# A change to a kernel

A Trainium2 kernel in Tile for eight cores. Each change is traced through the code before it is run; then its result is given, and at the end why.

## The inputs

From the reference program:

~~~python
D_MODEL = 2048
BATCH = 1
SEQ = 256
DEPTH = 2
CHUNK = 64
EPS = 1e-6
NEG_INF = -1e30
RET_HEADS = 8
RET_DK = D_MODEL // 16
RET_DV = D_MODEL // 16
RET_QK = RET_HEADS * RET_DK
RET_WIDTH = RET_HEADS * RET_DV
ROPE_BASE = 10000.0
POOL_WIDTH = D_MODEL - RET_WIDTH
POOL_WINDOWS = (2, 4, 8, 16)
POOL_GROUPS = len(POOL_WINDOWS)
POOL_GROUP_DIM = POOL_WIDTH // POOL_GROUPS
ATTN_HEADS = 32
KV_HEADS = 4
HEAD_DIM = D_MODEL // ATTN_HEADS
WINDOW = 128
WINDOW_CHUNKS = WINDOW // CHUNK
D_FF = 4 * D_MODEL
EVEN_IN = 2 * RET_QK + 2 * RET_WIDTH + POOL_WIDTH
ODD_IN = (ATTN_HEADS + 2 * KV_HEADS) * HEAD_DIM
N_EVEN = (DEPTH + 1) // 2
N_ODD = DEPTH // 2
kernel_name = "hybrid_retention_pool_swa_trunk"
_drawn_inputs = setup_float32
def setup_float32(seed: int = 0) -> dict:
    key = jax.random.key(0)
    ks = jax.random.split(key, 16)
    f32 = jnp.float32
    nrm = lambda k, shape, scale: (jax.random.normal(k, shape, f32) * scale)
    return {
        "x": nrm(ks[0], (BATCH, SEQ, D_MODEL), 1.0),
        "mix_norm": 1.0 + nrm(ks[1], (DEPTH, D_MODEL), 0.05),
        "mlp_norm": 1.0 + nrm(ks[2], (DEPTH, D_MODEL), 0.05),
        "w1": nrm(ks[3], (DEPTH, D_MODEL, D_FF), D_MODEL ** -0.5),
        "w2": nrm(ks[4], (DEPTH, D_FF, D_MODEL), D_FF ** -0.5),
        "rp_w_in": nrm(ks[5], (N_EVEN, D_MODEL, EVEN_IN), D_MODEL ** -0.5),
        "pool_w": nrm(ks[6], (N_EVEN, POOL_GROUPS, POOL_GROUP_DIM, POOL_GROUP_DIM), POOL_GROUP_DIM ** -0.5),
        "pool_scale": 1.0 + nrm(ks[7], (N_EVEN, POOL_WIDTH), 0.1),
        "rp_w_out": nrm(ks[8], (N_EVEN, D_MODEL, D_MODEL), D_MODEL ** -0.5),
        "attn_w_qkv": nrm(ks[9], (N_ODD, D_MODEL, ODD_IN), D_MODEL ** -0.5),
        "attn_b_qkv": nrm(ks[10], (N_ODD, ODD_IN), 0.02),
        "attn_sinks": nrm(ks[11], (N_ODD, ATTN_HEADS), 0.5),
        "attn_w_o": nrm(ks[12], (N_ODD, D_MODEL, D_MODEL), D_MODEL ** -0.5),
        "attn_b_o": nrm(ks[13], (N_ODD, D_MODEL), 0.02),
        "final_norm": 1.0 + nrm(ks[14], (D_MODEL,), 0.05),
    }
def setup_float32(seed=0):
    import zlib
    import numpy as np
    out = dict(_drawn_inputs(seed))
    spreads = {}
    factors = {'attn_b_qkv': 5.333, 'attn_sinks': 8.0, 'attn_b_o': 4.639}
    for name, (base, spread) in spreads.items():
        noise = np.random.default_rng([zlib.crc32(name.encode()), seed]).standard_normal(out[name].shape)
        drawn = base * np.exp(spread * noise) if base else spread * noise
        out[name] = __import__('jax').numpy.asarray(drawn.astype(out[name].dtype))
    for name, factor in factors.items():
        out[name] = (out[name] * factor).astype(out[name].dtype)
    return out
def setup_inputs():
    return {k: jnp.asarray(v).astype(jnp.bfloat16) for k, v in setup_float32(0).items()}
~~~

## The kernel

This version passes the check below. Parts that the changes do not touch are left out, as marked.

~~~python
import numpy as np
import ml_dtypes
from concourse import bass, mybir
BF, F32 = mybir.dt.bfloat16, mybir.dt.float32
ALU, ACTF = mybir.AluOpType, mybir.ActivationFunctionType
AX = mybir.AxisListType
PE = mybir.EngineType.PE
G8 = [list(range(8))]
EPS = 1e-6
A8 = ("core_a", "core_b", "hbm")
def input_shard_spec():
    return {
        "w1": (None, None, A8),
        "w2": (None, A8, None),
        "rp_w_out": (None, None, A8),
        "attn_w_o": (None, None, A8),
        "pool_w": (None, ("core_a", "core_b"), None, "hbm"),
        "pool_scale": (None, A8),
        "mlp_norm": (None, A8),
        "final_norm": (A8,),
        "attn_b_o": (None, A8),
        "attn_sinks": (None, A8),
    }
def _tables():
    per = np.zeros((8, 128, 5, 128), np.float64)
    j = np.arange(128)
    for r in range(8):
        g = 1.0 - 2.0 ** (-5.0 - r)
        same = (j[:, None] // 64) <= (j[None, :] // 64)
        per[r, :, 0] = np.where(same, g ** np.abs(j[:, None] - j[None, :]), 0.0) * 128 ** -0.5
        per[r, :, 1] = g ** (128.0 + j[None, :] - j[:, None]) * 128 ** -0.5
        w = (2, 4, 8, 16)[r // 2]
        s, t = np.arange(256)[:, None], np.arange(256)[None, :]
        pm = np.where((s <= t) & (s > t - w), 1.0 / np.minimum(t + 1, w), 0.0) - (s == t)
        per[r, :, 2] = pm[:128, :128]
        per[r, :, 3] = pm[:128, 128:]
        per[r, :, 4] = pm[128:, 128:]
    half = 64
    inv = 10000.0 ** (-np.arange(half) / half)
    ang = np.arange(256)[None, :] * inv[:, None]
    cos = np.concatenate([np.cos(ang), np.cos(ang)], 0)
    sin = np.concatenate([-np.sin(ang), np.sin(ang)], 0)
    com = np.concatenate([np.eye(128), cos, sin], 1)
    return per.astype(ml_dtypes.bfloat16), com.astype(ml_dtypes.bfloat16)
def kernel(tc, ins, outs):
    nc = tc.nc
    out = outs[0]
    per_np, com_np = _tables()
    per_d, com_d = nc.inline_tensor(per_np, "percore_tab"), nc.inline_tensor(com_np, "common_tab")
    pid = nc.sync.partition_id()
    V, S, T, P = nc.vector, nc.scalar, nc.tensor, nc.gpsimd
    with (
        tc.sbuf_pool(name="wt", bufs=1) as wt,
        tc.sbuf_pool(name="sb", bufs=1) as sb,
        tc.psum_pool(name="ps", bufs=1) as ps,
    ):
        def acc():
            return ps.tile([128, 512], F32, name="acc", bufs=5)
        def sm():
            return ps.tile([128, 512], F32, name="sm", bufs=3)
        chain, pend, ev = [], [], [None]
        def sync_dep(a, b, why):
            tc.add_manual_dep(
                a.ins, b.ins.name,
                mybir.DependencyInfo(mybir.DependencyClass.Sync, mybir.DependencyReason.DATA),
                reason=why,
            )
        def load(dst, src, paced=True):
            pend.append((dst, src, paced))
        def flush(n, after=None):
            first = True
            while pend and n > 0:
                dst, src, paced = pend.pop(0)
                d = nc.sync.dma_start(out=dst, in_=src)
                if paced:
                    if len(chain) >= 3:
                        sync_dep(d, chain[-3], "pace the weight stream")
                    if after is not None and first:
                        sync_dep(d, after, "let the exchange go first")
                    first = False
                    chain.append(d)
                    n -= 1
        xin = wt.tile([128, 2, 2048], BF, name="shared8k_b")
        com = sb.tile([128, 128 + 512], BF, name="com")
        per = sb.tile([128, 5, 128], BF, name="per")
        vec1 = sb.tile([16, 128], BF, name="vec1")
        vec2 = sb.tile([16, 128], BF, name="vec2")
        bv_bc = sb.tile([128, 64], BF, name="bv_bc")
        sk_bc = sb.tile([128, 4], BF, name="sk_bc")
        fg_bc = sb.tile([128, 256], BF, name="fg_bc")
        bo_row = sb.tile([1, 256], BF, name="bo_row")
        Win = wt.tile([128, 12288], BF, name="shared24k")
        Wqk = Win[:, 0:4096].rearrange("p (s k n) -> p s k n", k=16, s=2)
        Wvg = Win[:, 4096:8192].rearrange("p (s k n) -> p s k n", k=16, s=2)
        Wp = Win[:, 8192:12288].rearrange("p (k n) -> p k n", k=16)
        wi = ins["rp_w_in"][0].rearrange("(k p) n -> p k n", p=128)
        load(com[:, 0:128], com_d[:, 0:128], False)
        load(vec1[:], ins["mix_norm"][0].rearrange("(k p) -> k p", p=128), False)
        load(xin[:, 0], ins["x"][0, 0:128, :], False)
        load(xin[:, 1], ins["x"][0, 128:256, :], False)
        load(Wqk[:, 0], wi[:, :, bass.ds(pid * 128, 128)])
        load(com[:, 128:640], com_d[:, 128:640], False)
        load(Wqk[:, 1], wi[:, :, bass.ds(1024 + pid * 128, 128)])
        load(per[:], per_d[bass.ds(pid, 1)].rearrange("o p a b -> (o p) a b"), False)
        load(Wvg[:, 0], wi[:, :, bass.ds(2048 + pid * 128, 128)])
        load(Wp[:], wi[:, :, bass.ds(4096 + (pid // 2) * 256, 256)])
        Wpl = wt.tile([128, 2, 128], BF, name="Wpl")
        load(Wpl[:], ins["pool_w"][0, 0].rearrange("(c p) n -> p c n", p=128), False)
        load(Wvg[:, 1], wi[:, :, bass.ds(3072 + pid * 128, 128)])
        xs = sb.tile([128, 2, 256], BF, name="xs")
        load(xs[:], ins["x"][0, :, bass.ds(pid * 256, 256)].rearrange("(h p) c -> p h c", p=128), False)
        load(vec2[0:1], ins["pool_scale"][:, :], False)
        two = lambda ap: ap.rearrange("(m p) -> m p", p=128)
        load(vec2[1:5], ins["mlp_norm"].rearrange("l (m p) -> (l m) p", p=128), False)
        load(vec2[5:7], two(ins["mix_norm"][1, bass.ds(pid * 256, 256)]), False)
        load(vec2[7:9], two(ins["attn_b_qkv"][0, bass.ds(pid * 256, 256)]), False)
        load(vec2[9:10, 0:64], ins["attn_b_qkv"][:, bass.ds(2048 + (pid // 2) * 64, 64)], False)
        load(vec2[9:10, 64:128], ins["attn_b_qkv"][:, bass.ds(2048 + (pid // 2) * 64, 64)], False)
        Wo0 = wt.tile([128, 16, 256], BF, name="shared8k")
        for c in range(2):
            load(Wo0[:, 8 * c:8 * c + 8], ins["rp_w_out"][0].rearrange("(k p) n -> p k n", p=128)[:, 8 * c:8 * c + 8])
        def load_w1(l, name):
            W = wt.tile([128, 16, 1024], BF, name=name)
            src = ins["w1"][l].rearrange("(k p) n -> p k n", p=128)
            for c in range(4):
                for b in range(2):
                    load(W[:, 8 * b:8 * b + 8, 256 * c:256 * c + 256], src[:, 8 * b:8 * b + 8, 256 * c:256 * c + 256])
            return W
        W1a = load_w1(0, "W1a")
        load(bv_bc[:], ins["attn_b_qkv"][:, bass.ds(2304 + (pid // 2) * 64, 64)].partition_broadcast(128).rearrange("q o n -> q (o n)"), False)
# ... lines 131 to 133 left out
        W2a = wt.tile([128, 8, 2048], BF, name="W2a")
# ... lines 135 to 137 left out
        Wq = wt.tile([128, 16, 256], BF, name="Wq")
        Wkk = wt.tile([128, 16, 128], BF, name="Wkk")
        Wv = wt.tile([128, 16, 64], BF, name="Wv")
# ... lines 141 to 145 left out
        Wo1 = wt.tile([128, 16, 256], BF, name="shared8k")
# ... lines 147 to 149 left out
        W2b0 = wt.tile([128, 6, 2048], BF, name="shared24k")
        W2b1 = wt.tile([128, 2, 2048], BF, name="shared8k_b")
# ... lines 152 to 154 left out
        W1 = [W1a, W1b]
        ident = com[:, 0:128]
        cosT, sinT = com[:, 128:384], com[:, 384:640]
        ident_f = sb.tile([128, 128], F32, name="ident_f")
        ones_f = sb.tile([128, 128], F32, name="ones_f")
        ones_r = sb.tile([1, 128], BF, name="ones_r")
        mhalf = sb.tile([128, 1], F32, name="mhalf")
        gain0 = sb.tile([128, 16], F32, name="gain0")
        col = sb.tile([128, 16], F32, name="col")
        bvf = sb.tile([128, 64], F32, name="bvf")
        skf = sb.tile([128, 4], F32, name="skf")
        kw = [sb.tile([128, 192], BF, name=f"kw{h}") for h in range(2)]
        vs = [sb.tile([128, 64], BF, name=f"vs{h}") for h in range(2)]
        vn = [sb.tile([128, 64], BF, name=f"vn{h}") for h in range(2)]
        EXf = [sb.tile([128, 8, 130], F32, name=f"EX{h}") for h in range(2)]
        EX = [t[:].bitcast(BF) for t in EXf]
        LB = [sb.tile([128, 2048], BF, name=f"LB{h}") for h in range(2)]
        CAT = [t[:].rearrange("p (r a t) -> p r a t", r=8, a=2) for t in LB]
        YR = [[t[:].rearrange("p (s r t) -> p s r t", s=2, r=8)[:, s] for s in range(2)] for t in LB]
        xres = [sb.tile([128, 256], F32, name=f"xres{h}") for h in range(2)]
        n_sems = 24
        nsem = [0]
        with tc.collective(
            replica_groups=G8,
            shared_outs=[t[:] for t in EXf] + [t[:] for t in LB],
            sems=n_sems,
        ) as cc:
            def bcast(dst, src, **kw):
                s = cc.sems[nsem[0]]
                nsem[0] += 1
                inc = cc.remote_dma_broadcast_einops(dst, src, remote_sem=s, **kw)
                cc.wait_inc(s, inc, acquire=[dst])
            def adv(g, n=None):
                k = 0
                while n is None or k < n:
                    try:
                        next(g)
                    except StopIteration:
                        return False
                    k += 1
                return True
            def xk(h, k):
                return EX[h][:, k // 2, (k % 2) * 128:(k % 2) * 128 + 128]
            def power(dst, src):
                P.tensor_tensor(dst, src, mhalf[:], ALU.pow)
            def stats(ss):
                st = sb.tile([128, 4], F32, name="st", bufs=4)
                V.tensor_scalar(st[:, 3:4], ss, 1.0 / 2048, EPS, ALU.mult, ALU.add)
                V.reciprocal(st[:, 0:1], st[:, 3:4])
                return st
            def stats_rstd(st):
                power(st[:, 1:2], st[:, 3:4])
            def stats_ag(h):
                ss = sb.tile([128, 1], F32, name="ss", bufs=2)
                V.tensor_reduce(ss[:], EXf[h][:, :, 128:130], axis=AX.XY, op=ALU.add)
                return stats(ss[:])
            pxs = [None, None]
            def send_prep(h, s):
                if s == 0:
                    pxs[h] = sb.tile([128, 130], F32, name="px", bufs=2)
                sq = sb.tile([128, 128], BF, name="sq", bufs=2)
                S.activation(sq[:], xres[h][:, 128 * s:128 * s + 128], ACTF.Square, accum_out=pxs[h][:, 128 + s:129 + s])
            def send_T(h, s, g0):
                p = sm()
                T.transpose(p[:, 0:128], xres[h][:, 128 * s:128 * s + 128], ident_f[:])
                dst = pxs[h][:].bitcast(BF)[:, 128 * s:128 * s + 128]
                g = col[:, g0 + s:g0 + s + 1]
                if s == 0:
                    S.activation(dst, p[:, 0:128], ACTF.Copy, scale=g)
                else:
                    ev[0] = V.tensor_scalar(dst, p[:, 0:128], g, None, ALU.mult)
            def send_go(h):
                bcast(EXf[h][:], pxs[h][:], repeat="R p f -> S p R f")
            def warm(n):
                p = sm()
                for _ in range(n):
                    T.matmul(p[:], ident, com[:, 128:640], start=True, stop=True)
            def head():
                V.memset(ones_f[:], 1.0)
                V.memset(ones_r[:], 1.0)
                P.memset(mhalf[:], -0.5)
                P.memset(kw[0][:, 0:64], 0.0)
                P.memset(vs[0][0:64], 0.0)
                p = sm()
                T.transpose(p[:, 0:8].bitcast(BF), vec1[:], ident[0:16, 0:16])
                V.tensor_copy(gain0[:], p[:, 0:8].bitcast(BF))
                V.tensor_copy(ident_f[:], ident)
            st0 = [None, None]
            def xT(h):
                for q in range(2):
                    p = acc()
                    pb = p[:].bitcast(BF)
                    for i in range(8):
                        T.transpose(pb[:, 128 * i:128 * i + 128], xin[:, h, 128 * (8 * q + i):128 * (8 * q + i) + 128], ident)
                    n = 3 - q
                    V.tensor_tensor(
                        EX[h][:, 4 * q:4 * q + n, 0:256].rearrange("p a (b t) -> p a b t", b=2),
                        pb[:, 0:256 * n].rearrange("p (a b t) -> p a b t", a=n, b=2),
                        gain0[:, 8 * q:8 * q + 2 * n].rearrange("p (a b) -> p a b", a=n).unsqueeze(3).broadcast_to([128, n, 2, 128]),
                        ALU.mult,
                    )
                    for i in range(2 * n, 8):
                        k = 8 * q + i
                        S.activation(xk(h, k), pb[:, 128 * i:128 * i + 128], ACTF.Copy, scale=gain0[:, k:k + 1])
            def xstats(h):
                ss = sb.tile([128, 1], F32, name="ss", bufs=2)
                s2 = sb.tile([128, 2], F32, name="s2", bufs=2)
                for i in range(2):
                    junk = sb.tile([128, 8, 128], BF, name="ys", bufs=2)
                    S.activation(junk[:].rearrange("p a t -> p (a t)"), xin[:, h, 1024 * i:1024 * i + 1024], ACTF.Square,
                                 accum_out=s2[:, i:i + 1])
                V.tensor_tensor(ss[:], s2[:, 0:1], s2[:, 1:2], ALU.add)
                st0[h] = st = stats(ss[:])
                stats_rstd(st)
            def xstats_half(h):
                V.tensor_scalar(st0[h][:, 2:3], st0[h][:, 1:2], 0.5, None, ALU.mult)
            def cols():
                p = sm()
                pb = p[:, 0:16].bitcast(BF)
                T.transpose(pb[:, 0:10], vec2[0:10], ident[0:10, 0:10])
                V.tensor_copy(col[:, 0:10], pb[:, 0:10])
            qkp, vgp = [None, None], [None, None]
            kr, vv, pp, gts = [None, None], [None, None], [None, None], [None, None]
            def m0_qk(h, s):
                if s == 0:
                    qkp[h] = acc()
                p = qkp[h]
                for k in range(16):
                    T.matmul(p[:, 128 * s:128 * s + 128], Wqk[:, s, k], xk(h, k), start=(k == 0), stop=(k == 15))
            def m0_rope(h):
                pv = qkp[h][:, 0:256].rearrange("p (s t) -> p s t", s=2)
                a = sb.tile([128, 2, 128], F32, name="f3", bufs=1)
                b = sb.tile([128, 2, 128], F32, name="rot_b", bufs=1)
                tk = slice(128 * h, 128 * h + 128)
                c = cosT[:, tk].unsqueeze(1).broadcast_to([128, 2, 128])
                V.tensor_tensor(a[:], pv, c, ALU.mult)
                for lo, hi in ((0, 64), (64, 0)):
                    V.tensor_tensor(
                        b[lo:lo + 64], pv[hi:hi + 64],
                        sinT[lo:lo + 64, tk].unsqueeze(1).broadcast_to([64, 2, 128]), ALU.mult)
                r = sb.tile([128, 2, 128], BF, name="qkr", bufs=2)
                V.tensor_tensor(r[:], a[:], b[:], ALU.add)
                kr[h] = r
            def m0_v(h):
                p = vgp[h] = acc()
                for k in range(16):
                    T.matmul(p[:, 0:128], xk(h, k), Wvg[:, 0, k], start=(k == 0), stop=(k == 15))
                v = sb.tile([128, 128], BF, name="v0", bufs=2)
                V.tensor_scalar(v[:], p[:, 0:128], st0[h][:, 0:1], None, ALU.mult)
                vv[h] = v
            def m0_p(h):
                p = acc()
                for k in range(16):
                    T.matmul(p[:, 256:512], xk(h, k), Wp[:, k], start=(k == 0), stop=(k == 15))
                pt = sb.tile([128, 256], BF, name="pt", bufs=2)
                S.activation(pt[:], p[:, 256:512], ACTF.Copy, scale=st0[h][:, 1:2])
                pp[h] = pt
            def m0_g(h):
                p = vgp[h]
                for k in range(16):
                    T.matmul(p[:, 128:256], xk(h, k), Wvg[:, 1, k], start=(k == 0), stop=(k == 15))
                th = sb.tile([128, 128], F32, name="th", bufs=2)
                S.activation(th[:], p[:, 128:256], ACTF.Tanh, scale=st0[h][:, 2:3])
                gt = sb.tile([128, 128], F32, name="gt", bufs=2)
                V.scalar_tensor_tensor(gt[:], th[:], 1.0, p[:, 128:256], ALU.add, ALU.mult)
                gts[h] = gt
            cps, ons, dTs = [None, None], [None, None], [None, None]
            def m0_score(h):
                srcs = [(0, 0)] if h == 0 else [(0, 1), (1, 0)]
                p = sm()
                for n, (j, blk) in enumerate(srcs):
                    T.matmul(p[:, 128 * n:128 * n + 128], kr[j][:, 1], kr[h][:, 0], start=True, stop=True)
                sT = []
                for n, (j, blk) in enumerate(srcs):
                    s = sb.tile([128, 128], BF, name="sT", bufs=3)
                    V.tensor_tensor(s[:], p[:, 128 * n:128 * n + 128], per[:, blk], ALU.mult)
                    sT.append((s, j))
                return sT
            def m0_av(h, sT):
                st = st0[h]
                o = sm()
                for n, (s, j) in enumerate(sT):
                    T.matmul(o[:, 0:128], s[:], vv[j][:], start=(n == 0), stop=(n == len(sT) - 1))
                bs = sb.tile([128, 8], F32, name="bs", bufs=2)
                mv = sb.tile([128, 4], F32, name="mv", bufs=2)
                V.bn_stats(bs[:, 0:6], o[:, 0:128])
                V.bn_aggr(mv[:, 0:2], bs[:, 0:6])
                V.tensor_scalar(mv[:, 2:3], mv[:, 1:2], st[:, 0:1], EPS, ALU.mult, ALU.add)
                power(mv[:, 3:4], mv[:, 2:3])
                V.tensor_scalar(mv[:, 2:3], mv[:, 3:4], st[:, 0:1], 0.5, ALU.mult, ALU.mult)
                on = sb.tile([128, 128], F32, name="on", bufs=2)
                V.tensor_scalar(on[:], o[:, 0:128], mv[:, 0:1], mv[:, 2:3], ALU.subtract, ALU.mult)
                ons[h] = on
            def m0_diff(h):
                d = sm()
                psrc = [(0, 2)] if h == 0 else [(0, 3), (1, 4)]
                for c in range(2):
                    for n, (j, blk) in enumerate(psrc):
                        T.matmul(d[:, 128 * c:128 * c + 128], pp[j][:, 128 * c:128 * c + 128], per[:, blk],
                                 start=(n == 0), stop=(n == len(psrc) - 1))
                dT = sb.tile([128, 2, 128], BF, name="dT", bufs=2)
                S.copy(dT[:], d[:, 0:256].rearrange("p (c t) -> p c t", c=2))
                dTs[h] = dT
            def m0_y(h):
                cps[h] = sb.tile([128, 2, 128], BF, name="cp", bufs=2)
                y = sm()
                for c in range(2):
                    T.matmul(y[:, 0:128], Wpl[:, c], dTs[h][:, c], start=(c == 0), stop=(c == 1))
                S.activation(cps[h][:, 1], y[:, 0:128], ACTF.Copy, scale=col[:, 0:1])
            def m0_fin(h):
                rt = sb.tile([128, 128], BF, name="rt", bufs=2)
                V.tensor_tensor(rt[:], ons[h][:], gts[h][:], ALU.mult)
                t = sm()
                tb = t[:, 0:64].bitcast(BF)
                T.transpose(tb, rt[:], ident)
                ev[0] = V.tensor_copy(cps[h][:, 0], tb)
                bcast(CAT[h], cps[h][:], repeat="R p a t -> S p R a t")
# ... lines 372 to 387 left out
            def mlp_up(h, l):
                u = sb.tile([128, 8, 128], BF, name="uT", bufs=2)
                uT[h] = u
                for g in range(4):
# ... lines 392 to 399 left out
                    r = sb.tile([128, 256], BF, name="relu", bufs=2)
# ... lines 401 to 406 left out
            def w2v(l, k, s, g):
                return W2[l](k).rearrange("p (r s c) -> p s r c", r=8, s=2)[:, s, 4 * g:4 * g + 4]
            def evac(ys, g, p, act=False):
                src, dst = p[:].rearrange("p (a t) -> p a t", a=4), ys[:, 4 * g:4 * g + 4]
                ev[0] = S.copy(dst, src) if g == 0 or act else V.tensor_copy(dst, src)
            def down(h, l, act=False):
                for s in range(2):
                    ys = sb.tile([128, 8, 128], BF, name="ys", bufs=2)
# ... lines 415 to 424 left out
            def down_k(h, l):
# ... lines 426 to 432 left out
                for s in range(2):
                    ys = sb.tile([128, 8, 128], BF, name="ys", bufs=2)
# ... lines 435 to 438 left out
            def mlp_acc(h, s, pe):
                c = slice(128 * s, 128 * s + 128)
                if pe:
                    y = sm()[:, 0:128]
                    for R in range(8):
                        T.matmul(y, ident, YR[h][s][:, R], start=(R == 0), stop=(R == 7))
                else:
                    y = sb.tile([128, 128], F32, name="ysum", bufs=2)[:]
                    V.tensor_reduce(y, YR[h][s].rearrange("p r t -> p t r"), axis=AX.X, op=ALU.add)
                V.scalar_tensor_tensor(xres[h][:, c], y, mst[h][:, 0:1], xres[h][:, c], ALU.mult, ALU.add)
            def mlp_sum(h, s, pe=False):
                mlp_acc(h, s, pe)
                send_prep(h, s)
            def mix1_prep():
                P.tensor_copy(Wkk[:, :, 64:128], Wkk[:, :, 0:64])
            qs = [None, None]
            def mix1_in(h):
                st = stats_ag(h)
                stats_rstd(st)
                dg = sb.tile([128, 128], F32, name="dg", bufs=2)
# ... lines 459 to 470 left out
                rb = sb.tile([128, 128], F32, name="rb", bufs=2)
                S.copy(rb[:], rp[:, 0:128])
                z = sb.tile([128, 3, 128], F32, name="f3", bufs=1)
                V.tensor_tensor(z[:], p[:, 0:384].rearrange("p (a t) -> p a t", a=3),
                                rb[:].unsqueeze(1).broadcast_to([128, 3, 128]), ALU.mult)
                q = sb.tile([128, 2, 128], BF, name="q1", bufs=2)
# ... lines 477 to 486 left out
            def mix1_core(h):
# ... lines 488 to 496 left out
                mx = sb.tile([128, 2, 2], F32, name="mx", bufs=1)
                nsk = skf[:].rearrange("p (a t) -> p a t", a=2)
                nm = sb.tile([128, 2, 2], F32, name="nm", bufs=1)
                sd = sb.tile([128, 2, 2], F32, name="sd", bufs=1)
                e = sb.tile([128, 2, 2, 128], BF, name="e1", bufs=1)
                den = sb.tile([128, 2, 2], F32, name="den", bufs=1)
                es = sb.tile([128, 2, 2], F32, name="es", bufs=1)
# ... lines 504 to 526 left out
                pT = sb.tile([128, 2, 2, 128], BF, name="pT", bufs=1)
# ... lines 528 to 537 left out
                cp = sb.tile([128, 2, 128], BF, name="cp", bufs=2)
                ev[0] = V.tensor_copy(cp[:], ov)
                bcast(CAT[h], cp[:], repeat="R p a t -> S p R a t")
            FE = [[t[:].rearrange("p r f -> p (r f)").rearrange("p (s r f) -> p s r f", s=2, r=8)[:, s] for s in range(2)] for t in EXf]
            def fin_sum(h, s, pe=False):
                c = slice(128 * s, 128 * s + 128)
                mlp_acc(h, s, pe)
                px = sb.tile([128, 65], F32, name="pxf", bufs=2)
                sq = sb.tile([128, 128], BF, name="sq", bufs=2)
                S.activation(sq[:], xres[h][:, c], ACTF.Square, accum_out=px[:, 64:65])
                V.tensor_tensor(px[:, 0:64].bitcast(BF), xres[h][:, c], fg_bc[:, c], ALU.mult)
                bcast(FE[h][s], px[:], repeat="R p f -> S p R f")
            def fin_out(h):
                st = fin_st[h]
                V.tensor_reduce(st[:, 1:2], FE[h][1][:, :, 64], axis=AX.X, op=ALU.add)
                V.tensor_scalar(st[:, 3:4], st[:, 1:2], 1.0 / 2048, st[:, 0:1], ALU.mult, ALU.add)
                power(st[:, 2:3], st[:, 3:4])
                fo = wt.tile([128, 2048], BF, name="Wq")
                f8 = fo[:].rearrange("p (r s c) -> p r s c", r=8, s=2)
                for s in range(2):
                    V.tensor_scalar(f8[:, 0:4, s], FE[h][s][:, 0:4, 0:64].bitcast(BF), st[:, 2:3], None, ALU.mult)
                    S.activation(f8[:, 4:8, s], FE[h][s][:, 4:8, 0:64].bitcast(BF), ACTF.Copy, scale=st[:, 2:3])
                for c in range(2):
                    nc.sync.dma_start(out=out[0, 128 * h:128 * h + 128, 1024 * c:1024 * c + 1024], in_=fo[:, 1024 * c:1024 * c + 1024])
            fin_st = [None, None]
            def fin_half(h):
                st = fin_st[h] = sb.tile([128, 4], F32, name="st", bufs=4)
                V.tensor_reduce(st[:, 1:2], FE[h][0][:, :, 64], axis=AX.X, op=ALU.add)
                V.tensor_scalar(st[:, 0:1], st[:, 1:2], 1.0 / 2048, EPS, ALU.mult, ALU.add)
            with tc.manual_schedule(engines={PE, mybir.EngineType.SP, mybir.EngineType.DVE, mybir.EngineType.Activation, mybir.EngineType.Pool}):
                flush(7)
                head()
                xT(0)
                xT(1)
                warm(2)
                m0_qk(0, 0)
                m0_qk(1, 0)
                warm(4)
                m0_qk(0, 1)
                m0_rope(0)
                m0_qk(1, 1)
                m0_rope(1)
                xstats(0)
                xstats(1)
                sT0 = m0_score(0)
                m0_v(0)
                sT1 = m0_score(1)
                m0_v(1)
                xstats_half(0)
                xstats_half(1)
                m0_p(0)
                m0_av(0, sT0)
                m0_p(1)
                m0_av(1, sT1)
                m0_diff(0)
                m0_g(0)
                cols()
                m0_diff(1)
                m0_y(0)
                m0_g(1)
                flush(2)
                m0_fin(0)
                m0_y(1)
                m0_fin(1)
                flush(2, ev[0])
                warm(9)
                k0 = lambda R, s: 8 * s + R
                adv(out_proj(0, Wo0, k0, False))
                for s in range(2):
                    send_T(0, s, 1)
                send_go(0)
                flush(12, ev[0])
                adv(out_proj(1, Wo0, k0, False))
                for s in range(2):
                    send_T(1, s, 1)
                send_go(1)
                warm(2)
                a, b = mlp_up(0, 0), mlp_up(1, 0)
                adv(a)
# ... lines 617 to 700 left out
~~~

## The check

Each version is built for the chip and then run in the instruction-level simulator with its race detector on. The run must end, and the outputs must be finite and agree with the reference within bounds. A version can fail by a data race, a semaphore race, a deadlock, NaN or inf, wrong values, a read of memory that it has not written, or a refusal by the build. The simulator fills memory that was never written with NaN and refuses most reads of bytes that still belong to an earlier tile. Tile gives a tile its slot at its first write; tiles of one tag take their slots in the order in which the code first writes them, while other ready work may be reordered; a deadlock over slots is found when the kernel is built.

## Change 1, to the kernel above

~~~diff
--- before.py
+++ after.py
@@ -1,6 +1,7 @@
 import numpy as np
 import ml_dtypes
 from concourse import bass, mybir
+from concourse.replica_groups import PhysicalAddress, get_dma_mask_from_physical, logical_to_physical_core_id
 BF, F32 = mybir.dt.bfloat16, mybir.dt.float32
 ALU, ACTF = mybir.AluOpType, mybir.ActivationFunctionType
 AX = mybir.AxisListType
@@ -48,6 +49,8 @@
     per_np, com_np = _tables()
     per_d, com_d = nc.inline_tensor(per_np, "percore_tab"), nc.inline_tensor(com_np, "common_tab")
     pid = nc.sync.partition_id()
+    kap = pid % 2
+    kv, ka = nc.vector.partition_id() % 2, nc.scalar.partition_id() % 2
     V, S, T, P = nc.vector, nc.scalar, nc.tensor, nc.gpsimd
     with (
         tc.sbuf_pool(name="wt", bufs=1) as wt,
@@ -80,33 +83,31 @@
                     first = False
                     chain.append(d)
                     n -= 1
-        xin = wt.tile([128, 2, 2048], BF, name="shared8k_b")
+        xin = wt.tile([128, 2, 1024], BF, name="shared8k_b")
         com = sb.tile([128, 128 + 512], BF, name="com")
         per = sb.tile([128, 5, 128], BF, name="per")
-        vec1 = sb.tile([16, 128], BF, name="vec1")
+        vec1 = sb.tile([8, 128], BF, name="vec1")
         vec2 = sb.tile([16, 128], BF, name="vec2")
         bv_bc = sb.tile([128, 64], BF, name="bv_bc")
         sk_bc = sb.tile([128, 4], BF, name="sk_bc")
         fg_bc = sb.tile([128, 256], BF, name="fg_bc")
         bo_row = sb.tile([1, 256], BF, name="bo_row")
-        Win = wt.tile([128, 12288], BF, name="shared24k")
-        Wqk = Win[:, 0:4096].rearrange("p (s k n) -> p s k n", k=16, s=2)
-        Wvg = Win[:, 4096:8192].rearrange("p (s k n) -> p s k n", k=16, s=2)
-        Wp = Win[:, 8192:12288].rearrange("p (k n) -> p k n", k=16)
-        wi = ins["rp_w_in"][0].rearrange("(k p) n -> p k n", p=128)
+        Win = wt.tile([128, 5, 8, 256], BF, name="shared24k")
+        wi = ins["rp_w_in"][0, bass.ds(kap * 1024, 1024)].rearrange("(k p) n -> p k n", p=128)
         load(com[:, 0:128], com_d[:, 0:128], False)
-        load(vec1[:], ins["mix_norm"][0].rearrange("(k p) -> k p", p=128), False)
-        load(xin[:, 0], ins["x"][0, 0:128, :], False)
-        load(xin[:, 1], ins["x"][0, 128:256, :], False)
-        load(Wqk[:, 0], wi[:, :, bass.ds(pid * 128, 128)])
+        load(vec1[:], ins["mix_norm"][0, bass.ds(kap * 1024, 1024)].rearrange("(k p) -> k p", p=128), False)
+        for h in range(2):
+            load(xin[:, h], ins["x"][0, 128 * h:128 * h + 128, bass.ds(kap * 1024, 1024)], False)
+        half = pid // 2
+        load(Win[:, 0], wi[:, :, bass.ds(half * 256, 256)])
         load(com[:, 128:640], com_d[:, 128:640], False)
-        load(Wqk[:, 1], wi[:, :, bass.ds(1024 + pid * 128, 128)])
+        load(Win[:, 1], wi[:, :, bass.ds(1024 + half * 256, 256)])
+        load(Win[:, 2], wi[:, :, bass.ds(2048 + half * 256, 256)])
         load(per[:], per_d[bass.ds(pid, 1)].rearrange("o p a b -> (o p) a b"), False)
-        load(Wvg[:, 0], wi[:, :, bass.ds(2048 + pid * 128, 128)])
-        load(Wp[:], wi[:, :, bass.ds(4096 + (pid // 2) * 256, 256)])
+        load(Win[:, 4], wi[:, :, bass.ds(4096 + half * 256, 256)])
         Wpl = wt.tile([128, 2, 128], BF, name="Wpl")
         load(Wpl[:], ins["pool_w"][0, 0].rearrange("(c p) n -> p c n", p=128), False)
-        load(Wvg[:, 1], wi[:, :, bass.ds(3072 + pid * 128, 128)])
+        load(Win[:, 3], wi[:, :, bass.ds(3072 + half * 256, 256)])
         xs = sb.tile([128, 2, 256], BF, name="xs")
         load(xs[:], ins["x"][0, :, bass.ds(pid * 256, 256)].rearrange("(h p) c -> p h c", p=128), False)
         load(vec2[0:1], ins["pool_scale"][:, :], False)
@@ -171,12 +172,14 @@
         LB = [sb.tile([128, 2048], BF, name=f"LB{h}") for h in range(2)]
         CAT = [t[:].rearrange("p (r a t) -> p r a t", r=8, a=2) for t in LB]
         YR = [[t[:].rearrange("p (s r t) -> p s r t", s=2, r=8)[:, s] for s in range(2)] for t in LB]
+        RX = sb.tile([128, 1540], BF, name="RX")
+        SX = sb.tile([128, 1540], BF, name="SX")
         xres = [sb.tile([128, 256], F32, name=f"xres{h}") for h in range(2)]
-        n_sems = 24
+        n_sems = 28
         nsem = [0]
         with tc.collective(
             replica_groups=G8,
-            shared_outs=[t[:] for t in EXf] + [t[:] for t in LB],
+            shared_outs=[t[:] for t in EXf] + [t[:] for t in LB] + [RX[:]],
             sems=n_sems,
         ) as cc:
             def bcast(dst, src, **kw):
@@ -184,6 +187,19 @@
                 nsem[0] += 1
                 inc = cc.remote_dma_broadcast_einops(dst, src, remote_sem=s, **kw)
                 cc.wait_inc(s, inc, acquire=[dst])
+            def pair_send(pieces):
+                slots = []
+                for _ in pieces:
+                    slots.append(cc.sems[nsem[0]])
+                    nsem[0] += 1
+                for arm in tc.SwitchCoreId([mybir.EngineType.Pool], n=128):
+                    phys = logical_to_physical_core_id(arm.logical ^ 1, arm.node_id_4)
+                    to = PhysicalAddress.from_phys(phys, node_id=arm.node_id_4)
+                    mask = get_dma_mask_from_physical(arm.pa.phys, phys)
+                    for (lo, hi), sl in zip(pieces, slots):
+                        cc.remote_dma(RX[:, lo:hi], SX[:, lo:hi], remote_sem=sl, pid=to.pnc, routing_id=to.rid, dma_engine_mask=mask)
+                for (lo, hi), sl in zip(pieces, slots):
+                    cc.wait_inc(sl, 16, acquire=[RX[:, lo:hi]])
             def adv(g, n=None):
                 k = 0
                 while n is None or k < n:
@@ -229,6 +245,7 @@
                 p = sm()
                 for _ in range(n):
                     T.matmul(p[:], ident, com[:, 128:640], start=True, stop=True)
+            QK, VV, PG = 0, 512, 772
             def head():
                 V.memset(ones_f[:], 1.0)
                 V.memset(ones_r[:], 1.0)
@@ -236,36 +253,37 @@
                 P.memset(kw[0][:, 0:64], 0.0)
                 P.memset(vs[0][0:64], 0.0)
                 p = sm()
-                T.transpose(p[:, 0:8].bitcast(BF), vec1[:], ident[0:16, 0:16])
-                V.tensor_copy(gain0[:], p[:, 0:8].bitcast(BF))
+                T.transpose(p[:, 0:4].bitcast(BF), vec1[:], ident[0:8, 0:8])
+                V.tensor_copy(gain0[:, 0:8], p[:, 0:4].bitcast(BF))
                 V.tensor_copy(ident_f[:], ident)
             st0 = [None, None]
             def xT(h):
-                for q in range(2):
-                    p = acc()
-                    pb = p[:].bitcast(BF)
-                    for i in range(8):
-                        T.transpose(pb[:, 128 * i:128 * i + 128], xin[:, h, 128 * (8 * q + i):128 * (8 * q + i) + 128], ident)
-                    n = 3 - q
-                    V.tensor_tensor(
-                        EX[h][:, 4 * q:4 * q + n, 0:256].rearrange("p a (b t) -> p a b t", b=2),
-                        pb[:, 0:256 * n].rearrange("p (a b t) -> p a b t", a=n, b=2),
-                        gain0[:, 8 * q:8 * q + 2 * n].rearrange("p (a b) -> p a b", a=n).unsqueeze(3).broadcast_to([128, n, 2, 128]),
-                        ALU.mult,
-                    )
-                    for i in range(2 * n, 8):
-                        k = 8 * q + i
-                        S.activation(xk(h, k), pb[:, 128 * i:128 * i + 128], ACTF.Copy, scale=gain0[:, k:k + 1])
+                p = acc()
+                pb = p[:].bitcast(BF)
+                for i in range(8):
+                    T.transpose(pb[:, 128 * i:128 * i + 128], xin[:, h, 128 * i:128 * i + 128], ident)
+                n = 2 + h
+                V.tensor_tensor(
+                    EX[h][:, 0:n, 0:256].rearrange("p a (b t) -> p a b t", b=2),
+                    pb[:, 0:256 * n].rearrange("p (a b t) -> p a b t", a=n, b=2),
+                    gain0[:, 0:2 * n].rearrange("p (a b) -> p a b", a=n).unsqueeze(3).broadcast_to([128, n, 2, 128]),
+                    ALU.mult,
+                )
+                for i in range(2 * n, 8):
+                    S.activation(xk(h, i), pb[:, 128 * i:128 * i + 128], ACTF.Copy, scale=gain0[:, i:i + 1])
+            def ss_col(t, h):
+                return t[:, VV + 130 * h + 128:VV + 130 * h + 130].bitcast(F32)
+            def xsq(h):
+                junk = sb.tile([128, 8, 128], BF, name="ys", bufs=2)
+                S.activation(junk[:].rearrange("p a t -> p (a t)"), xin[:, h], ACTF.Square, accum_out=ss_col(SX, h))
             def xstats(h):
                 ss = sb.tile([128, 1], F32, name="ss", bufs=2)
-                s2 = sb.tile([128, 2], F32, name="s2", bufs=2)
-                for i in range(2):
-                    junk = sb.tile([128, 8, 128], BF, name="ys", bufs=2)
-                    S.activation(junk[:].rearrange("p a t -> p (a t)"), xin[:, h, 1024 * i:1024 * i + 1024], ACTF.Square,
-                                 accum_out=s2[:, i:i + 1])
-                V.tensor_tensor(ss[:], s2[:, 0:1], s2[:, 1:2], ALU.add)
+                V.tensor_tensor(ss[:], ss_col(SX, h), ss_col(RX, h), ALU.add)
                 st0[h] = st = stats(ss[:])
                 stats_rstd(st)
+            def pool_mats():
+                V.tensor_scalar(pm[:, 0:2], per[:, 2:4], st0[0][:, 1:2], None, ALU.mult)
+                V.tensor_scalar(pm[:, 2], per[:, 4], st0[1][:, 1:2], None, ALU.mult)
             def xstats_half(h):
                 V.tensor_scalar(st0[h][:, 2:3], st0[h][:, 1:2], 0.5, None, ALU.mult)
             def cols():
@@ -273,50 +291,73 @@
                 pb = p[:, 0:16].bitcast(BF)
                 T.transpose(pb[:, 0:10], vec2[0:10], ident[0:10, 0:10])
                 V.tensor_copy(col[:, 0:10], pb[:, 0:10])
-            qkp, vgp = [None, None], [None, None]
+            qkp, vp, pgp = [None, None], [None, None], [None, None]
             kr, vv, pp, gts = [None, None], [None, None], [None, None], [None, None]
+            pm = sb.tile([128, 3, 128], BF, name="pm")
+            def head_ds(eng, own):
+                c = kv if eng is V else ka
+                return bass.ds(c * 128 if own else 128 - c * 128, 128)
             def m0_qk(h, s):
                 if s == 0:
                     qkp[h] = acc()
-                p = qkp[h]
-                for k in range(16):
-                    T.matmul(p[:, 128 * s:128 * s + 128], Wqk[:, s, k], xk(h, k), start=(k == 0), stop=(k == 15))
+                for m in range(2):
+                    for k in range(8):
+                        c = 256 * s + 128 * m
+                        T.matmul(qkp[h][:, c:c + 128], Win[:, s, k, 128 * m:128 * m + 128], xk(h, k), start=(k == 0), stop=(k == 7))
+                if s == 1:
+                    S.copy(SX[:, QK + 256 * h:QK + 256 * h + 256].rearrange("p (s t) -> p s t", s=2),
+                           qkp[h][:].rearrange("p (s m) -> p s m", s=2)[:, :, head_ds(S, False)])
+            def m0_v(h):
+                p = vp[h] = acc()
+                for k in range(8):
+                    T.matmul(p[:, 0:256], xk(h, k), Win[:, 2, k], start=(k == 0), stop=(k == 7))
+                c = VV + 130 * h
+                S.copy(SX[:, c:c + 128], p[:, head_ds(S, False)])
+            def m0_p(h):
+                p = pgp[h] = acc()
+                for k in range(8):
+                    T.matmul(p[:, 0:256], xk(h, k), Win[:, 4, k], start=(k == 0), stop=(k == 7))
+            def m0_g(h):
+                p = pgp[h]
+                for k in range(8):
+                    T.matmul(p[:, 256:512], xk(h, k), Win[:, 3, k], start=(k == 0), stop=(k == 7))
+                c = PG + 384 * h
+                S.copy(SX[:, c:c + 256], p[:, 0:256])
+                V.tensor_copy(SX[:, c + 256:c + 384], p[:, 256:512][:, head_ds(V, False)])
             def m0_rope(h):
-                pv = qkp[h][:, 0:256].rearrange("p (s t) -> p s t", s=2)
+                z = sb.tile([128, 2, 128], F32, name="rot_z", bufs=1)
+                V.tensor_tensor(z[:], qkp[h][:].rearrange("p (s m) -> p s m", s=2)[:, :, head_ds(V, True)],
+                                RX[:, QK + 256 * h:QK + 256 * h + 256].rearrange("p (s t) -> p s t", s=2), ALU.add)
                 a = sb.tile([128, 2, 128], F32, name="f3", bufs=1)
                 b = sb.tile([128, 2, 128], F32, name="rot_b", bufs=1)
                 tk = slice(128 * h, 128 * h + 128)
                 c = cosT[:, tk].unsqueeze(1).broadcast_to([128, 2, 128])
-                V.tensor_tensor(a[:], pv, c, ALU.mult)
+                V.tensor_tensor(a[:], z[:], c, ALU.mult)
                 for lo, hi in ((0, 64), (64, 0)):
                     V.tensor_tensor(
-                        b[lo:lo + 64], pv[hi:hi + 64],
-                        sinT[lo:lo + 64, tk].unsqueeze(1).broadcast_to([64, 2, 128]), ALU.mult)
+                        b[lo:lo + 64], z[hi:hi + 64],
+                        sinT[hi:hi + 64, tk].unsqueeze(1).broadcast_to([64, 2, 128]), ALU.mult)
                 r = sb.tile([128, 2, 128], BF, name="qkr", bufs=2)
-                V.tensor_tensor(r[:], a[:], b[:], ALU.add)
+                V.tensor_tensor(r[:], a[:], b[:], ALU.subtract)
                 kr[h] = r
-            def m0_v(h):
-                p = vgp[h] = acc()
-                for k in range(16):
-                    T.matmul(p[:, 0:128], xk(h, k), Wvg[:, 0, k], start=(k == 0), stop=(k == 15))
+            def m0_vsum(h):
                 v = sb.tile([128, 128], BF, name="v0", bufs=2)
-                V.tensor_scalar(v[:], p[:, 0:128], st0[h][:, 0:1], None, ALU.mult)
+                c = VV + 130 * h
+                V.tensor_tensor(v[:], vp[h][:, head_ds(V, True)], RX[:, c:c + 128], ALU.add)
                 vv[h] = v
-            def m0_p(h):
-                p = acc()
-                for k in range(16):
-                    T.matmul(p[:, 256:512], xk(h, k), Wp[:, k], start=(k == 0), stop=(k == 15))
+            def m0_psum(h):
                 pt = sb.tile([128, 256], BF, name="pt", bufs=2)
-                S.activation(pt[:], p[:, 256:512], ACTF.Copy, scale=st0[h][:, 1:2])
+                c = PG + 384 * h
+                V.tensor_tensor(pt[:], pgp[h][:, 0:256], RX[:, c:c + 256], ALU.add)
                 pp[h] = pt
-            def m0_g(h):
-                p = vgp[h]
-                for k in range(16):
-                    T.matmul(p[:, 128:256], xk(h, k), Wvg[:, 1, k], start=(k == 0), stop=(k == 15))
+            def m0_gsum(h):
+                c = PG + 384 * h
+                z = sb.tile([128, 128], F32, name="gz", bufs=2)
+                V.tensor_tensor(z[:], pgp[h][:, 256:512][:, head_ds(V, True)], RX[:, c + 256:c + 384], ALU.add)
                 th = sb.tile([128, 128], F32, name="th", bufs=2)
-                S.activation(th[:], p[:, 128:256], ACTF.Tanh, scale=st0[h][:, 2:3])
+                S.activation(th[:], z[:], ACTF.Tanh, scale=st0[h][:, 2:3])
                 gt = sb.tile([128, 128], F32, name="gt", bufs=2)
-                V.scalar_tensor_tensor(gt[:], th[:], 1.0, p[:, 128:256], ALU.add, ALU.mult)
+                V.scalar_tensor_tensor(gt[:], th[:], 1.0, z[:], ALU.add, ALU.mult)
                 gts[h] = gt
             cps, ons, dTs = [None, None], [None, None], [None, None]
             def m0_score(h):
@@ -327,7 +368,7 @@
                 sT = []
                 for n, (j, blk) in enumerate(srcs):
                     s = sb.tile([128, 128], BF, name="sT", bufs=3)
-                    V.tensor_tensor(s[:], p[:, 128 * n:128 * n + 128], per[:, blk], ALU.mult)
+                    V.scalar_tensor_tensor(s[:], p[:, 128 * n:128 * n + 128], st0[j][:, 0:1], per[:, blk], ALU.mult, ALU.mult)
                     sT.append((s, j))
                 return sT
             def m0_av(h, sT):
@@ -347,10 +388,10 @@
                 ons[h] = on
             def m0_diff(h):
                 d = sm()
-                psrc = [(0, 2)] if h == 0 else [(0, 3), (1, 4)]
+                psrc = [(0, 0)] if h == 0 else [(0, 1), (1, 2)]
                 for c in range(2):
                     for n, (j, blk) in enumerate(psrc):
-                        T.matmul(d[:, 128 * c:128 * c + 128], pp[j][:, 128 * c:128 * c + 128], per[:, blk],
+                        T.matmul(d[:, 128 * c:128 * c + 128], pp[j][:, 128 * c:128 * c + 128], pm[:, blk],
                                  start=(n == 0), stop=(n == len(psrc) - 1))
                 dT = sb.tile([128, 2, 128], BF, name="dT", bufs=2)
                 S.copy(dT[:], d[:, 0:256].rearrange("p (c t) -> p c t", c=2))
@@ -569,34 +610,43 @@
                 head()
                 xT(0)
                 xT(1)
-                warm(2)
-                m0_qk(0, 0)
-                m0_qk(1, 0)
-                warm(4)
-                m0_qk(0, 1)
+                for s in range(2):
+                    for h in range(2):
+                        m0_qk(h, s)
+                xsq(0)
+                xsq(1)
+                pair_send([(QK, VV)])
+                m0_v(0)
+                m0_v(1)
+                pair_send([(VV, PG)])
+                m0_p(0)
                 m0_rope(0)
-                m0_qk(1, 1)
+                m0_p(1)
+                m0_g(0)
                 m0_rope(1)
+                m0_g(1)
+                pair_send([(PG + 384 * h, PG + 384 * h + 384) for h in range(2)])
                 xstats(0)
                 xstats(1)
                 sT0 = m0_score(0)
-                m0_v(0)
+                m0_vsum(0)
+                m0_vsum(1)
                 sT1 = m0_score(1)
-                m0_v(1)
+                m0_av(0, sT0)
+                pool_mats()
+                m0_av(1, sT1)
                 xstats_half(0)
                 xstats_half(1)
-                m0_p(0)
-                m0_av(0, sT0)
-                m0_p(1)
-                m0_av(1, sT1)
+                cols()
+                m0_gsum(0)
+                m0_psum(0)
                 m0_diff(0)
-                m0_g(0)
-                cols()
-                m0_diff(1)
                 m0_y(0)
-                m0_g(1)
                 flush(2)
                 m0_fin(0)
+                m0_gsum(1)
+                m0_psum(1)
+                m0_diff(1)
                 m0_y(1)
                 m0_fin(1)
                 flush(2, ev[0])
~~~

### Trace

1. The hunks in order.
   - Import of physical address helpers.
   - `kap`, `kv`, `ka`: core parity on SP, DVE and ACT.
   - Loads: `xin` [128,2,1024], `vec1` [8,128], `Win` [128,5,8,256]. Each core takes half of the contraction rows and 256 columns per section.
   - New `RX` and `SX` [128,1540] BF; `n_sems` 24 to 28; `RX` joins `shared_outs`.
   - `pair_send`: a switch over cores on Pool, one semaphore per piece, a wait for 16.
   - `head` and `xT`: eight blocks instead of sixteen.
   - `xsq` and `xstats`: half sums, then a pair sum. `pool_mats` writes the new `pm`.
   - `m0_qk`, `m0_v`, `m0_p`, `m0_g`: partials sent through `SX`. `m0_rope`, `m0_vsum`, `m0_psum`, `m0_gsum`: sums, with new tags `rot_z` and `gz`.
   - `m0_score` scales by `st0[j]`; `m0_diff` reads `pm`; the schedule is reordered.

2. Do the loads match? Paced loads before were four `Wqk`/`Wvg` parts, `Wp`, and two of `Wo0`, which is 7. Now they are five `Win` sections and two of `Wo0`, again 7, so `flush(7)` stops at the same point. For pid 5, `half` is 2 and `kap` is 1. Columns 512 to 767 hold heads 4 and 5, and the own head starts at `c * 128` = 128. The other starts at 128 − 128 = 0, which is head 4, the partner's.

3. Are the offsets inside the tile? QK is 0 to 512. VV is 512 to 772, with statistics at 640 to 642 and 770 to 772. PG is 772 to 1540, 384 per half. The F32 views start at bytes 1280 and 1540, both multiples of 4. `xsq` writes them before `pair_send([(VV, PG)])`, so each byte sent has a writer. `S.copy` and `V.tensor_copy` fill the 384 PG columns as 256 + 128.

4. Can a wait be met by another increment? The sends take 1, 1 and 2 new semaphores, matching 24 + 4. Each piece has its own `sl`. `RX` is written once per range, so no earlier reader can be overrun. `SX` ranges are also written once. The helper waits for a count of 16; the Trainium skill does not say how the engine mask of this helper behaves.

5. Can the two cores wait on each other? For its data, the first send depends only on local `m0_qk` copies. `m0_rope(0)` on DVE waits for the partner's first send. The third send depends on `m0_g`, whose DVE copies sit behind `m0_rope`. The powers of `xstats` on Pool come after that send. Every chain ends in a send that depends only on earlier sends, so there is no cycle.

6. Do PSUM slots hold? The `acc` order is xT0, xT1, qkp0, qkp1, vp0 in five slots; vp1 takes xT0's, pgp0 takes xT1's, pgp1 takes qkp0's. The last needs `m0_rope(0)`, which is issued before `m0_p(1)`. The `sm` tiles each have their evacuation issued in the same helper.

7. Does `start=True` destroy another group? In `qkp[h]` the four 128-column groups run one after another. In `pgp[h]`, `m0_g` clears bits of a bank whose first half is already finished. The Trainium skill's PSUM page says that data stays when bits are cleared, so the p half survives. ACT and DVE reads of one bank are serialised by Tile's bank tracking.

8. Do the moved factors keep the values? Score rows are keys, so `st0[j][:, 0:1]` per partition replaces the former scale on v. Pool matrix rows are source tokens; `pm[:, 0:2]` takes `st0[0]` and `pm[:, 2]` takes `st0[1]`, matching `(0,0)`, `(0,1)`, `(1,2)`. In rope, `sinT[hi:hi + 64]` has the opposite sign to `sinT[lo:lo + 64]`, and the sum became `ALU.subtract`. Both inputs now start in the same quadrant, as two SBUF inputs should.

9. Can a peer overwrite `EX` early? A peer's `send_go(0)` uses out_proj, whose body is partly left out. It reads `CAT[0]` by the `k0` layout, which includes this core's `m0_fin(0)`. That consumes `gts[0]`, hence the last `xk(0, k)` matmuls. The same order holds for half 1.

10. Does the memory fit? The growth is `RX` and `SX` at 3080 bytes each (3104 padded), `rot_z` 1024, `gz` 2 × 512, `pm` 768, less `s2` 64: 6208 + 1024 + 1024 + 768 − 64 = 8960 bytes. `Win` and `xin` shrink, but `W2b0` keeps "shared24k" at 24576 and `W2b1` keeps "shared8k_b" at 8192, so nothing returns.

11. What was free before? The load of `W1b` lies in left out lines; take it first as a tile of its own. Weights: 3 × 32768 (`W1a`, `W2a`, `W1b`) + 24576 + 3 × 8192 (two shared 8k, `Wq`) + 4096 + 2048 + 512 = 154112 bytes.
   The other pool before the change:
   - tables, vectors and `xs`: 5280
   - constants: 1728
   - `kw`, `vs`, `vn`: 1280
   - `EX` and `LB`: 16512
   - `xres`: 2048
   - `ys` and `uT`: 8192
   - `f3`, `rot_b`, `qkr`, `v0`, `pt`, `th`, `gt`: 7168
   - `sT`, `on`, `dT`, `cp`, `rt`: 4352
   - `relu`, `ysum`, `dg`, `rb`, `q1`, `e1`, `pT`: 7168
   - `px`, `pxf`, `sq`: 2176
   - small ones: about 544

   Together 56448, total about 210560.

12. The Trainium skill's SBUF page gives about 208 KiB usable, 212992 bytes. The old version leaves about 2432 bytes. The new one needs about 210560 + 8960 = 219520, over by about 6.4 KiB. If `W1b` reused the tag of `W1a`, the total would be about 186752 and would fit. Against that reading, `W2b` is cut into 24k and 8k pieces to reuse freed slots, and `fo` borrows "Wq" for 4 KiB. Both fit a pool with almost nothing free. The point is strong but rests on an unseen tag.

13. Do other operands break a rule? `m0_rope`, `m0_vsum`, `m0_psum` and `m0_gsum` each read one PSUM tensor and one SBUF tensor on DVE. Pool touches no PSUM. Register-held PSUM offsets are used for reads only and stay within 0 to 256. Nothing refuses here.

14. Weighing. Data flow, semaphores, slots and arithmetic all close on printed lines, apart from `out_proj` in step 9. The one fault found is space: 8960 bytes of growth against about 2.4 KiB of room, provided that `W1b` is a tile of its own. It would be met first, at allocation, on every schedule. The forecast is a refusal by the build for lack of SBUF. A pass would have as its riskiest access the partner's write into `RX`, closed by `cc.wait_inc(sl, 16, acquire=[RX[:, lo:hi]])`.

Verdict before the run: the build refuses it (chance of passing: 42 in 100).

### Result

The version was refused by the build.

~~~text
ValueError: Not enough space for pool "sb" with 63.875 kb per partition, max_allocated=0 in MemoryType.SB. There was 57.34375 kb per partition left
Pool allocated at kernel.py:66
~~~

## Trying a fix

Steps 10 to 12 found this fault: "sb" asks for 63.875 kb, which is their 56448 + 8960 = 65408 bytes, against 57.34375 kb left, 58720 bytes. A repair must free 6688 bytes; idle slots of printed later tags can supply them.

~~~diff
--- before.py
+++ after.py
@@ -174,5 +174,5 @@
         YR = [[t[:].rearrange("p (s r t) -> p s r t", s=2, r=8)[:, s] for s in range(2)] for t in LB]
         RX = sb.tile([128, 1540], BF, name="RX")
-        SX = sb.tile([128, 1540], BF, name="SX")
+        SX = wt.tile([128, 1540], BF, name="Wkk")
         xres = [sb.tile([128, 256], F32, name=f"xres{h}") for h in range(2)]
         n_sems = 28
@@ -294,5 +294,5 @@
             qkp, vp, pgp = [None, None], [None, None], [None, None]
             kr, vv, pp, gts = [None, None], [None, None], [None, None], [None, None]
-            pm = sb.tile([128, 3, 128], BF, name="pm")
+            pm = sb.tile([128, 3, 128], BF, name="e1", bufs=1)
             def head_ds(eng, own):
                 c = kv if eng is V else ka
@@ -326,5 +326,5 @@
                 V.tensor_copy(SX[:, c + 256:c + 384], p[:, 256:512][:, head_ds(V, False)])
             def m0_rope(h):
-                z = sb.tile([128, 2, 128], F32, name="rot_z", bufs=1)
+                z = sb.tile([128, 2, 128], F32, name="pT", bufs=1)
                 V.tensor_tensor(z[:], qkp[h][:].rearrange("p (s m) -> p s m", s=2)[:, :, head_ds(V, True)],
                                 RX[:, QK + 256 * h:QK + 256 * h + 256].rearrange("p (s t) -> p s t", s=2), ALU.add)
@@ -338,5 +338,5 @@
                         b[lo:lo + 64], z[hi:hi + 64],
                         sinT[hi:hi + 64, tk].unsqueeze(1).broadcast_to([64, 2, 128]), ALU.mult)
-                r = sb.tile([128, 2, 128], BF, name="qkr", bufs=2)
+                r = sb.tile([128, 2, 128], BF, name="q1", bufs=2)
                 V.tensor_tensor(r[:], a[:], b[:], ALU.subtract)
                 kr[h] = r
@@ -353,5 +353,5 @@
             def m0_gsum(h):
                 c = PG + 384 * h
-                z = sb.tile([128, 128], F32, name="gz", bufs=2)
+                z = sb.tile([128, 128], F32, name="rb", bufs=2)
                 V.tensor_tensor(z[:], pgp[h][:, 256:512][:, head_ds(V, True)], RX[:, c + 256:c + 384], ALU.add)
                 th = sb.tile([128, 128], F32, name="th", bufs=2)
~~~

The moves free 3104 + 768 + 1024 + 1024 + 1024 = 6944 bytes, so "sb" needs 58464 of 58720. No slot grows: SX's 3080 bytes fit Wkk's 4096. Each borrower is last used before the mixer-1 tiles, and the Wkk load, flushed later, waits for the pair sends. The new risk is the thin 256 bytes and that wait on reads inside switch arms; the exchange itself has not run yet and could hide a second fault. Chance of passing: 75 in 100.

The patched version passed the check.

The run confirms that the freed bytes let the pool fit and that nothing fails behind the refusal; the patched version was not run on a chip. The patch cures the fault for the check and keeps the pair exchange. It gives up separate buffers: the `Wkk` load now waits for the pair sends. That this load is "flushed later" is likely, since its lines are left out. No hunk was tested alone. `per` under tag "Wv" is another possible place.

## Why change 1 failed

The rule comes from the build: a pool's slots, each tag taken at its largest tile times `bufs`, must fit in what the pool allocated before it leaves. Before the change "sb" took 56448 bytes, which left 2272 free and protected these lines. A staging tile needs no bytes of its own where it can use a slot that a tile needed only at another time already sizes.

On a chip. The build refuses this version, so no program exists and nothing reaches a chip.

The trace in hindsight. Right outcome by the right cause. Steps 10 to 12 decided it, and their size for the pool is exact.

Step 12 is slightly off: "leaves about 2432 bytes" is 2272, and "over by about 6.4 KiB" is 6.53125. It took the limit as 212992 bytes; the space left for "sb" plus step 11's 154112 for weights gives 212832.

Step 6 is false in "each have their evacuation issued in the same helper": `warm` only writes its `sm` tile and never evacuates it.

Step 11 guessed that `W1b` is a tile of its own, since its load is left out. The result settles that doubt: a shared tag would have left room. Step 9 rested on `out_proj` and called its body "partly left out"; only calls of it are printed, and its definition is left out entirely. The trace named no second fault, and the passing run of the patched version showed none.

To carry over. When a change adds staging tiles to a nearly full SBUF pool, add up the padded bytes times `bufs` of each new tag and the growth of each tag whose largest tile grew, and credit a shrunken tile only down to the largest tile that its tag still holds.
